# A change to a kernel

A Trainium2 kernel in Tile. Each change is traced through the code before it is run; then its result is given, and at the end why.

## The reference

~~~python
import numpy as np
def setup_inputs():
    batch, heads, seq, dim = (8, 12, 1024, 64)
    return {'Q': np.random.randn(batch, heads, seq, dim).astype(np.float32), 'K': np.random.randn(batch, heads, seq, dim).astype(np.float32), 'V': np.random.randn(batch, heads, seq, dim).astype(np.float32), 'stride': 64}
def reference(Q: np.ndarray, K: np.ndarray, V: np.ndarray, stride: int) -> np.ndarray:
    batch, heads, seq, dim = Q.shape
    scale = 1.0 / np.sqrt(dim)
    result = np.zeros_like(V)
    for i in range(seq):
        attend_positions = np.arange(0, seq, stride)
        q = Q[:, :, i:i + 1, :].copy()
        k = K[:, :, attend_positions, :].copy()
        v = V[:, :, attend_positions, :].copy()
        scores = np.einsum('bhqd,bhkd->bhqk', q, k) * scale
        weights = np.exp(scores - np.max(scores, axis=-1, keepdims=True))
        weights = weights / (np.sum(weights, axis=-1, keepdims=True) + 1e-10)
        result[:, :, i, :] = np.einsum('bhqk,bhkd->bhqd', weights, v)[:, :, 0, :]
    return result.astype(np.float32)
import numpy as _np_drawn
_drawn = setup_inputs
def setup_inputs():
    _np_drawn.random.seed(228257001)
    return _drawn()
~~~

## The kernel

This version passes the check below.

~~~python
import dataclasses
import math
from contextlib import ExitStack
import concourse.bass as bass
import concourse.tile as tile
from concourse import bass_utils, mybir
from concourse.masks import make_identity
from concourse._compat import with_exitstack
FP32 = mybir.dt.float32
BF16 = mybir.dt.bfloat16
I16 = mybir.dt.int16
I32 = mybir.dt.int32
AF = mybir.ActivationFunctionType
ALU = mybir.AluOpType
def _ap_with(ap: bass.AP, new_ap, extra_offset: int = 0) -> bass.AP:
    return dataclasses.replace(
        ap, ap=[list(p) for p in new_ap], offset=ap.offset + extra_offset
    )
def _copy(nc, out: bass.AP, in_: bass.AP):
    sides = [
        mybir.BassSymbolicTensorAccessPattern(
            ap=side.ap, dtype=side.dtype, bass_ap=side,
            is_dma=True, for_custom_bir_dma=True,
        )
        for side in (in_, out)
    ]
    return nc.sync.add_instruction(
        mybir.InstDMACopy(
            name=nc.get_next_instruction_name(), engine=mybir.EngineType.SP,
            ins=sides[:1], outs=sides[1:], queue="qSPDynamicHW",
            mode="Copy",
        )
    )
@with_exitstack
def kernel_body(
    ctx: ExitStack,
    tc: tile.TileContext,
    Q: bass.AP,
    K: bass.AP,
    V: bass.AP,
    stride: int,
    out: bass.AP,
):
    nc = tc.nc
    B, H, S, D = Q.shape
    NK = S // stride
    scale = 1.0 / math.sqrt(D)
    P = 128
    HG = 4
    NG = B * H // HG
    NC = NG // 2
    SD = S * D
    KW = P + NK
    assert B * H == NG * HG and S == 1024 and D == 64 and NK == 16
    QBUFS = 10
    OBUFS = 8
    const = ctx.enter_context(tc.tile_pool(name="const", bufs=1))
    qn_pool = ctx.enter_context(tc.tile_pool(name="qn", bufs=QBUFS))
    out_pool = ctx.enter_context(tc.tile_pool(name="outsb", bufs=OBUFS))
    qb_pool = ctx.enter_context(tc.tile_pool(name="qb", bufs=2))
    qt_pool = ctx.enter_context(tc.tile_pool(name="qt", bufs=2))
    rec_pool = ctx.enter_context(tc.tile_pool(name="rec", bufs=2))
    psum_sc = ctx.enter_context(tc.tile_pool(name="psc", bufs=2, space=bass.MemoryType.PSUM))
    psum_o = ctx.enter_context(tc.tile_pool(name="po", bufs=2, space=bass.MemoryType.PSUM))
    ctx.enter_context(tc.manual_schedule())
    k_raw = const.tile([P, NC, D], FP32, name="k_raw")
    v_raw = const.tile([P, NC, D], FP32, name="v_raw")
    kv_src = [[stride * D, P], [2 * HG * SD, NC], [1, D]]
    qn = {}
    def load(g):
        qn[g] = qn_pool.tile([P, 32 * D], FP32, name="qn", tag="qn")
        n = P if g < 2 else 32
        _copy(nc, qn[g], _ap_with(Q, [[HG * SD // n, n], [1, HG * SD // n]], g * HG * SD))
    nc.sync.dma_start(k_raw, _ap_with(K, kv_src))
    load(0)
    nc.sync.dma_start(v_raw, _ap_with(V, kv_src))
    for g in range(1, QBUFS):
        load(g)
    identity = const.tile([P, P], BF16, name="identity")
    make_identity(nc, identity)
    id_v = identity.rearrange("p (c b a k) -> p c b a k", c=2, b=2, a=2)
    perm_v = const.tile([P, 2, 2, 2, 2, NK], BF16, name="perm_v")
    iota_p = const.tile([P, 1], I16, name="iota_p")
    nc.gpsimd.iota(iota_p, pattern=[[0, 1]], base=0, channel_multiplier=1)
    col4 = const.tile([P, 4], I16, name="col4")
    nc.gpsimd.iota(col4, pattern=[[1, 4]], base=0, channel_multiplier=0)
    for c in range(2):
        for a in range(2):
            for e in range(2):
                nc.gpsimd.tensor_copy(
                    out=perm_v[:, c, a, :, e], in_=id_v[:, c, :, a]
                )
    k_t = const.tile([P, NG, 2, KW], BF16, name="k_t")
    nc.vector.memset(k_t[:, 0:8], 0.0)
    w_bufs = []
    for i in range(3):
        w = const.tile([P, 8, P], BF16, name=f"w{i}")
        nc.vector.memset(w, 0.0)
        w_bufs.append(w)
    nc.gpsimd.memset(k_t[:, 8:NG], 0.0)
    slot_i = const.tile([P, 1], I16, name="slot_i")
    nc.vector.tensor_scalar(
        out=slot_i, in0=iota_p, scalar1=4, scalar2=3,
        op0=ALU.logical_shift_right, op1=ALU.bitwise_and,
    )
    slot_f = const.tile([P, 1], FP32, name="slot_f")
    nc.vector.tensor_copy(out=slot_f, in_=slot_i)
    s_sel = const.tile([P, 4], BF16, name="s_sel")
    nc.vector.tensor_scalar(
        out=s_sel, in0=col4, scalar1=slot_f, scalar2=None, op0=ALU.is_equal
    )
    v_bufs = []
    for i in range(3):
        v = const.tile([P, 4 * D + 4], BF16, name=f"v{i}")
        nc.vector.tensor_copy(out=v[:, 4 * D :], in_=s_sel)
        v_bufs.append(v)
    mask = const.tile([P, 4, D], BF16, name="mask")
    nc.vector.tensor_copy(out=mask, in_=s_sel.unsqueeze(2).to_broadcast([P, 4, D]))
    k_bf = const.tile([P, NC, D], BF16, name="k_bf")
    k_r = const.tile([P, NC, D], BF16, name="k_r")
    v_bf = const.tile([P, NC, D], BF16, name="v_bf")
    v_rep = const.tile([P, NC, 2, D], BF16, name="v_rep")
    def key_rows(m):
        part = slice(4 * m, 4 * m + 4)
        nc.scalar.copy(k_bf[:, part], k_raw[:, part])
        nc.vector.transpose(
            k_r[:, part].rearrange("p n d -> p (n d)").bitcast(I32),
            k_bf[:, part].rearrange("p n d -> p (n d)").bitcast(I32),
        )
    def keys(m, c):
        for s in range(4):
            src, dst, col = 32 * (2 * c + s % 2), 32 * (2 * (s % 2) + s // 2), NK + 32 * s
            op = nc.vector.tensor_copy if m == 0 and s >= 2 else nc.scalar.copy
            op(
                k_t[dst : dst + 32, 8 * m + c : 8 * m + 8 : 2, :, col : col + NK],
                k_r[src : src + 32, 4 * m : 4 * m + 4].rearrange(
                    "p n (a k f) -> p a n f k", a=2, f=2
                )[:, s // 2],
            )
    def value_rows(n):
        for c in range(2):
            vp = psum_sc.tile([P, NC // 2, D], FP32, name="vp", tag="sc")
            nc.tensor.matmul(
                vp, lhsT=perm_v[:, c].rearrange("p a b e k -> p (a b e k)"),
                rhs=v_bf[:, 6 * n : 6 * n + 6], start=True, stop=True,
            )
            nc.vector.tensor_copy(out=v_rep[:, 6 * n : 6 * n + 6, c], in_=vp)
    qb, qt, wt, vb, rec, out_sb = {}, {}, {}, {}, {}, {}
    def values(g):
        vb[g] = v_bufs[g % 3]
        nc.gpsimd.tensor_tensor(
            out=vb[g][:, 0 : 4 * D].rearrange("p (s d) -> p s d", s=4), in0=mask,
            in1=v_rep[:, g // 2, g % 2].unsqueeze(1).to_broadcast([P, 4, D]),
            op=ALU.mult,
        )
    def cast(g):
        qb[g] = qb_pool.tile([P, 32 * D], BF16, name="qb", tag="qb")
        half = 16 * D
        nc.gpsimd.tensor_copy(out=qb[g][:, 0:half], in_=qn[g][:, 0:half])
        nc.scalar.copy(qb[g][:, half:], qn[g][:, half:])
    def transpose(g):
        qt[g] = qt_pool.tile([P, 32 * D], BF16, name="qt", tag="qt")
        nc.vector.transpose(qt[g].bitcast(I32), qb[g].bitcast(I32))
    def scores(g):
        sc = psum_sc.tile([P, 512], FP32, name="sc", tag="sc")
        q = qt[g]
        for e in range(2):
            for f in range(2):
                nc.tensor.matmul(
                    sc, lhsT=k_t[:, g, f, NK * (1 - e) : NK * (1 - e) + P],
                    rhs=_ap_with(
                        q, [q.ap[0], [D, 8], [16 * D, 2], [2, 32]],
                        extra_offset=8 * D * e + f,
                    ),
                    start=e + f == 0, stop=e + f == 2,
                )
        w = wt[g] = w_bufs[g % 3]
        for a in range(2):
            wa = w[64 * a : 64 * a + 64]
            nc.scalar.activation(
                out=_ap_with(wa, [wa.ap[0], [P, 8], [1, 2], [2, 32]], extra_offset=64 * a),
                in_=sc[64 * a : 64 * a + 64].rearrange("p (t x q) -> p t x q", t=8, x=2),
                func=AF.Exp, bias=0.0, scale=scale,
            )
    def outputs(g, c):
        if c == 0:
            out_sb[g] = out_pool.tile([P, 4, 8, D], FP32, name="out_sb", tag="out_sb")
            rec[g] = rec_pool.tile([P, 8, 4], FP32, name="rec", tag="rec")
        i0, n = ((0, 3), (3, 2), (5, 3))[c]
        ps = psum_o.tile([P, 3, 512], FP32, name="o_ps", tag="o")
        for i in range(n):
            nc.tensor.matmul(
                ps[:, i, 0 : 4 * D + 4], lhsT=wt[g][:, i0 + i], rhs=vb[g],
                start=True, stop=True,
            )
        r = rec[g][:, i0 : i0 + n]
        o = ps[:, 0:n, 0 : 4 * D].rearrange("p i (s d) -> p i s d", s=4)
        to = out_sb[g][:, :, i0 : i0 + n].rearrange("p s i d -> p i s d")
        by = r.unsqueeze(3).to_broadcast([P, n, 4, D])
        nc.vector.reciprocal(r, ps[:, 0:n, 4 * D : 4 * D + 4])
        if c < 2:
            nc.vector.tensor_tensor(out=to, in0=o, in1=by, op=ALU.mult)
        else:
            nc.scalar.copy(to, o)
            nc.gpsimd.tensor_tensor(out=to, in0=to, in1=by, op=ALU.mult)
    def store(g):
        o = out_sb[g]
        _copy(
            nc,
            _ap_with(out, [[16 * D, P], [2 * SD, 2], [1, 16 * D]], g * HG * SD),
            _ap_with(o, [o.ap[0], [1, 1], [1, 32 * D]]),
        )
    key_rows(0)
    keys(0, 0)
    cast(0)
    transpose(0)
    keys(0, 1)
    scores(0)
    cast(1)
    nc.vector.tensor_copy(out=v_bf, in_=v_raw)
    value_rows(0)
    values(0)
    values(1)
    transpose(1)
    cast(2)
    def ahead(g):
        if g + 2 < NG:
            transpose(g + 2)
        if g + 1 < NG:
            scores(g + 1)
        if g + 2 < NG:
            values(g + 2)
        if g + 3 < NG:
            cast(g + 3)
    for g in range(NG):
        if g > 0:
            ahead(g)
        for c in range(3):
            outputs(g, c)
        if g == 0:
            ahead(g)
        if g in (1, 5):
            key_rows(g // 4 + 1)
        if g in (2, 3, 6, 7):
            keys(g // 4 + 1, g % 4 - 2)
        if g == 4:
            value_rows(1)
        store(g)
        if g + QBUFS < NG:
            load(g + QBUFS)
_INS = ['Q', 'K', 'V', 'stride']
_OUTS = [((8, 12, 1024, 64), 'float32')]
_NUMBERS = {'stride': 64}
def kernel(**inputs):
    import numpy as _np
    import concourse.bacc as _bacc
    import concourse.tile as _tile
    from concourse import mybir as _mybir
    from concourse.bass_utils import run_bass_kernel_spmd as _run
    nc = _bacc.Bacc("TRN2", target_bir_lowering=False, num_devices=1)
    arrays, args = {}, []
    for name in _INS:
        if name in _NUMBERS:
            args.append(_NUMBERS[name])
            continue
        a = _np.ascontiguousarray(inputs[name])
        if a.dtype.kind in "iu":
            a = a.astype(_np.int64)
        arrays[f"in_{name}_dram"] = a
        args.append(nc.dram_tensor(f"in_{name}_dram", a.shape, _mybir.dt.from_np(a.dtype), kind="ExternalInput").ap())
    for i, (shape, dtype) in enumerate(_OUTS):
        dt = _mybir.dt.from_np(_np.dtype(dtype))
        args.append(nc.dram_tensor(f"out_{i}_dram", shape, dt, kind="ExternalOutput").ap())
    with _tile.TileContext(nc) as tc:
        kernel_body(tc, *args)
    r = _run(nc, [arrays], core_ids=[0])
    got = tuple(r.results[0][f"out_{i}_dram"] for i in range(len(_OUTS)))
    return got[0]
~~~

## The check

Each version is built for the chip and then run in the instruction-level simulator with its race detector on. The run must end, and the outputs must be finite and agree with the reference within bounds. A version can fail by a data race, a semaphore race, a deadlock, NaN or inf, wrong values, a read of memory that it has not written, or a refusal by the build. The simulator fills memory that was never written with NaN and refuses most reads of bytes that still belong to an earlier tile. Tile gives a tile its slot at its first write; tiles of one tag take their slots in the order in which the code first writes them, while other ready work may be reordered; a deadlock over slots is found when the kernel is built.

## Change 1, to the kernel above

~~~diff
--- before.py
+++ after.py
@@ -4,7 +4,6 @@
 import concourse.bass as bass
 import concourse.tile as tile
 from concourse import bass_utils, mybir
-from concourse.masks import make_identity
 from concourse._compat import with_exitstack
 FP32 = mybir.dt.float32
 BF16 = mybir.dt.bfloat16
@@ -31,6 +30,79 @@
             mode="Copy",
         )
     )
+class Program:
+    ENGINES = ("PE", "DVE", "ACT", "POOL", "SP")
+    def __init__(self, nc, tc):
+        self.nc, self.tc, self.ops = nc, tc, []
+        self.writer, self.readers = {}, {}
+    def op(self, engine, fn, reads=(), writes=(), after=(), lane=None):
+        i = len(self.ops)
+        deps, own = set(after), set()
+        for k in reads:
+            deps.add(self.writer.get(k))
+            own.add(self.writer.get(k))
+        for k in writes:
+            deps.update(self.readers.get(k, ()))
+            deps.add(self.writer.get(k))
+            own.add(self.writer.get(k))
+        deps.discard(None)
+        for k in reads:
+            self.readers.setdefault(k, []).append(i)
+        for k in writes:
+            self.writer[k], self.readers[k] = i, []
+        self.ops.append(dict(engine=engine, fn=fn, lane=lane or engine, deps=deps, own=own))
+        return i
+    def plan(self):
+        known = {e: {} for e in self.ENGINES}
+        before = {e: {} for e in self.ENGINES}
+        signals = set()
+        for i, o in enumerate(self.ops):
+            e, waits = o["engine"], []
+            for d in sorted(o["deps"], reverse=True):
+                p = self.ops[d]
+                if p["lane"] == e and (e == "PE" or d not in o["own"]):
+                    continue
+                if known[e].get(p["lane"], -1) >= d:
+                    continue
+                waits.append(d)
+                for k, v in p["done"].items():
+                    known[e][k] = max(known[e].get(k, -1), v)
+            o["waits"] = waits
+            signals.update(waits)
+            done = dict(known[e])
+            if o["lane"] == e:
+                for k, v in before[e].items():
+                    done[k] = max(done.get(k, -1), v)
+                before[e] = done
+            done[o["lane"]] = i
+            o["done"] = done
+        counts = {}
+        for i, o in enumerate(self.ops):
+            transfer = o["lane"] != o["engine"]
+            o["step"] = 16 if transfer else int(i in signals)
+            if o["step"]:
+                counts[o["lane"]] = counts.get(o["lane"], 0) + o["step"]
+            o["count"] = counts.get(o["lane"], 0)
+        return counts
+    def emit(self):
+        nc = self.nc
+        engines = {
+            "PE": nc.tensor, "DVE": nc.vector, "ACT": nc.scalar,
+            "POOL": nc.gpsimd, "SP": nc.sync,
+        }
+        counts = self.plan()
+        sems = {lane: self.tc.alloc_semaphore(f"at_{lane}") for lane in counts}
+        with self.tc.tile_critical(no_gpsimd_drain=True):
+            for o in self.ops:
+                for d in o["waits"]:
+                    p = self.ops[d]
+                    engines[o["engine"]].wait_ge(sems[p["lane"]], p["count"])
+                r = o["fn"]()
+                if o["step"]:
+                    r.then_inc(sems[o["lane"]], o["step"])
+            for lane, n in counts.items():
+                if lane.startswith("out"):
+                    nc.sync.wait_ge(sems[lane], n)
 @with_exitstack
 def kernel_body(
     ctx: ExitStack,
@@ -54,162 +126,188 @@
     assert B * H == NG * HG and S == 1024 and D == 64 and NK == 16
     QBUFS = 10
     OBUFS = 8
-    const = ctx.enter_context(tc.tile_pool(name="const", bufs=1))
-    qn_pool = ctx.enter_context(tc.tile_pool(name="qn", bufs=QBUFS))
-    out_pool = ctx.enter_context(tc.tile_pool(name="outsb", bufs=OBUFS))
-    qb_pool = ctx.enter_context(tc.tile_pool(name="qb", bufs=2))
-    qt_pool = ctx.enter_context(tc.tile_pool(name="qt", bufs=2))
-    rec_pool = ctx.enter_context(tc.tile_pool(name="rec", bufs=2))
-    psum_sc = ctx.enter_context(tc.tile_pool(name="psc", bufs=2, space=bass.MemoryType.PSUM))
-    psum_o = ctx.enter_context(tc.tile_pool(name="po", bufs=2, space=bass.MemoryType.PSUM))
-    ctx.enter_context(tc.manual_schedule())
-    k_raw = const.tile([P, NC, D], FP32, name="k_raw")
-    v_raw = const.tile([P, NC, D], FP32, name="v_raw")
+    sb = ctx.enter_context(tc.tile_pool(name="sb", bufs=1))
+    ps = ctx.enter_context(tc.tile_pool(name="ps", bufs=1, space=bass.MemoryType.PSUM))
+    k_raw = sb.tile([P, NC, D], FP32, name="k_raw")
+    v_raw = sb.tile([P, NC, D], FP32, name="v_raw")
+    qn = [sb.tile([P, 32 * D], FP32, name=f"qn{i}") for i in range(QBUFS)]
+    out_sb = [sb.tile([P, 4, 8, D], FP32, name=f"out_sb{i}") for i in range(OBUFS)]
+    qb = [sb.tile([P, 32 * D], BF16, name=f"qb{i}") for i in range(2)]
+    qt = [sb.tile([P, 32 * D], BF16, name=f"qt{i}") for i in range(2)]
+    rec = [sb.tile([P, 8, 4], FP32, name=f"rec{i}") for i in range(2)]
+    w_bufs = [sb.tile([P, 8, P], BF16, name=f"w{i}") for i in range(3)]
+    v_bufs = [sb.tile([P, 4 * D + 4], BF16, name=f"v{i}") for i in range(3)]
+    k_t = sb.tile([P, NG, 2, KW], BF16, name="k_t")
+    k_bf = sb.tile([P, NC, D], BF16, name="k_bf")
+    k_r = sb.tile([P, NC, D], BF16, name="k_r")
+    v_bf = sb.tile([P, NC, D], BF16, name="v_bf")
+    v_rep = sb.tile([P, NC, 2, D], BF16, name="v_rep")
+    identity = sb.tile([P, P], BF16, name="identity")
+    perm_v = sb.tile([P, 2, 2, 2, 2, NK], BF16, name="perm_v")
+    iota_p = sb.tile([P, 1], I16, name="iota_p")
+    col4 = sb.tile([P, 4], I16, name="col4")
+    slot_i = sb.tile([P, 1], I16, name="slot_i")
+    slot_f = sb.tile([P, 1], FP32, name="slot_f")
+    s_sel = sb.tile([P, 4], BF16, name="s_sel")
+    mask = sb.tile([P, 4, D], BF16, name="mask")
+    sc_ps = [ps.tile([P, 512], FP32, name=f"sc{i}") for i in range(2)]
+    o_ps = [ps.tile([P, 3, 512], FP32, name=f"o{i}") for i in range(2)]
+    prog = Program(nc, tc)
+    op = prog.op
+    sc_turn, o_turn = [0], [0]
+    def load(g):
+        n = P if g < 2 else 32
+        op("SP", lambda: _copy(
+            nc, qn[g % QBUFS],
+            _ap_with(Q, [[HG * SD // n, n], [1, HG * SD // n]], g * HG * SD),
+        ), writes=[f"qn{g % QBUFS}"], lane=f"q{g % QBUFS}")
     kv_src = [[stride * D, P], [2 * HG * SD, NC], [1, D]]
-    qn = {}
-    def load(g):
-        qn[g] = qn_pool.tile([P, 32 * D], FP32, name="qn", tag="qn")
-        n = P if g < 2 else 32
-        _copy(nc, qn[g], _ap_with(Q, [[HG * SD // n, n], [1, HG * SD // n]], g * HG * SD))
-    nc.sync.dma_start(k_raw, _ap_with(K, kv_src))
+    def load_rows(name, tile_, src):
+        op("SP", lambda: nc.sync.dma_start(tile_, _ap_with(src, kv_src)),
+           writes=[name], lane=name)
+    load_rows("k_raw", k_raw, K)
     load(0)
-    nc.sync.dma_start(v_raw, _ap_with(V, kv_src))
+    load_rows("v_raw", v_raw, V)
     for g in range(1, QBUFS):
         load(g)
-    identity = const.tile([P, P], BF16, name="identity")
-    make_identity(nc, identity)
+    op("POOL", lambda: nc.gpsimd.iota(iota_p, pattern=[[0, 1]], base=0, channel_multiplier=1),
+       writes=["iota_p"])
+    op("POOL", lambda: nc.gpsimd.iota(col4, pattern=[[1, 4]], base=0, channel_multiplier=0),
+       writes=["col4"])
+    op("POOL", lambda: nc.gpsimd.memset(identity, 0.0), writes=["identity"])
+    op("POOL", lambda: nc.gpsimd.affine_select(
+        out=identity, in_=identity, compare_op=ALU.not_equal, fill=1.0, base=0,
+        pattern=[[-1, P]], channel_multiplier=1,
+    ), reads=["identity"], writes=["identity"])
     id_v = identity.rearrange("p (c b a k) -> p c b a k", c=2, b=2, a=2)
-    perm_v = const.tile([P, 2, 2, 2, 2, NK], BF16, name="perm_v")
-    iota_p = const.tile([P, 1], I16, name="iota_p")
-    nc.gpsimd.iota(iota_p, pattern=[[0, 1]], base=0, channel_multiplier=1)
-    col4 = const.tile([P, 4], I16, name="col4")
-    nc.gpsimd.iota(col4, pattern=[[1, 4]], base=0, channel_multiplier=0)
     for c in range(2):
         for a in range(2):
             for e in range(2):
-                nc.gpsimd.tensor_copy(
+                op("POOL", lambda c=c, a=a, e=e: nc.gpsimd.tensor_copy(
                     out=perm_v[:, c, a, :, e], in_=id_v[:, c, :, a]
-                )
-    k_t = const.tile([P, NG, 2, KW], BF16, name="k_t")
-    nc.vector.memset(k_t[:, 0:8], 0.0)
-    w_bufs = []
+                ), reads=["identity"], writes=[f"perm{c}{a}{e}"])
+    op("DVE", lambda: nc.vector.memset(k_t[:, 0:8], 0.0),
+       writes=[f"k_t0{c}{s}" for c in range(2) for s in range(4)])
     for i in range(3):
-        w = const.tile([P, 8, P], BF16, name=f"w{i}")
-        nc.vector.memset(w, 0.0)
-        w_bufs.append(w)
-    nc.gpsimd.memset(k_t[:, 8:NG], 0.0)
-    slot_i = const.tile([P, 1], I16, name="slot_i")
-    nc.vector.tensor_scalar(
+        op("DVE", lambda i=i: nc.vector.memset(w_bufs[i], 0.0), writes=[f"w{i}{a}" for a in range(2)])
+    op("POOL", lambda: nc.gpsimd.memset(k_t[:, 8:NG], 0.0),
+       writes=[f"k_t{m}{c}{s}" for m in (1, 2) for c in range(2) for s in range(4)])
+    op("DVE", lambda: nc.vector.tensor_scalar(
         out=slot_i, in0=iota_p, scalar1=4, scalar2=3,
         op0=ALU.logical_shift_right, op1=ALU.bitwise_and,
-    )
-    slot_f = const.tile([P, 1], FP32, name="slot_f")
-    nc.vector.tensor_copy(out=slot_f, in_=slot_i)
-    s_sel = const.tile([P, 4], BF16, name="s_sel")
-    nc.vector.tensor_scalar(
+    ), reads=["iota_p"], writes=["slot_i"])
+    op("DVE", lambda: nc.vector.tensor_copy(out=slot_f, in_=slot_i), reads=["slot_i"], writes=["slot_f"])
+    op("DVE", lambda: nc.vector.tensor_scalar(
         out=s_sel, in0=col4, scalar1=slot_f, scalar2=None, op0=ALU.is_equal
-    )
-    v_bufs = []
+    ), reads=["col4", "slot_f"], writes=["s_sel"])
     for i in range(3):
-        v = const.tile([P, 4 * D + 4], BF16, name=f"v{i}")
-        nc.vector.tensor_copy(out=v[:, 4 * D :], in_=s_sel)
-        v_bufs.append(v)
-    mask = const.tile([P, 4, D], BF16, name="mask")
-    nc.vector.tensor_copy(out=mask, in_=s_sel.unsqueeze(2).to_broadcast([P, 4, D]))
-    k_bf = const.tile([P, NC, D], BF16, name="k_bf")
-    k_r = const.tile([P, NC, D], BF16, name="k_r")
-    v_bf = const.tile([P, NC, D], BF16, name="v_bf")
-    v_rep = const.tile([P, NC, 2, D], BF16, name="v_rep")
+        op("DVE", lambda i=i: nc.vector.tensor_copy(out=v_bufs[i][:, 4 * D :], in_=s_sel),
+           reads=["s_sel"], writes=[f"v{i}s"])
+    op("DVE", lambda: nc.vector.tensor_copy(
+        out=mask, in_=s_sel.unsqueeze(2).to_broadcast([P, 4, D])
+    ), reads=["s_sel"], writes=["mask"])
     def key_rows(m):
         part = slice(4 * m, 4 * m + 4)
-        nc.scalar.copy(k_bf[:, part], k_raw[:, part])
-        nc.vector.transpose(
+        op("ACT", lambda: nc.scalar.copy(k_bf[:, part], k_raw[:, part]),
+           reads=["k_raw"], writes=[f"k_bf{m}"])
+        op("DVE", lambda: nc.vector.transpose(
             k_r[:, part].rearrange("p n d -> p (n d)").bitcast(I32),
             k_bf[:, part].rearrange("p n d -> p (n d)").bitcast(I32),
-        )
+        ), reads=[f"k_bf{m}"], writes=[f"k_r{m}"])
     def keys(m, c):
         for s in range(4):
             src, dst, col = 32 * (2 * c + s % 2), 32 * (2 * (s % 2) + s // 2), NK + 32 * s
-            op = nc.vector.tensor_copy if m == 0 and s >= 2 else nc.scalar.copy
-            op(
+            e, fn = ("DVE", nc.vector.tensor_copy) if m == 0 and s >= 2 else ("ACT", nc.scalar.copy)
+            op(e, lambda fn=fn, s=s, src=src, dst=dst, col=col: fn(
                 k_t[dst : dst + 32, 8 * m + c : 8 * m + 8 : 2, :, col : col + NK],
                 k_r[src : src + 32, 4 * m : 4 * m + 4].rearrange(
                     "p n (a k f) -> p a n f k", a=2, f=2
                 )[:, s // 2],
-            )
+            ), reads=[f"k_r{m}"], writes=[f"k_t{m}{c}{s}"])
+    def sc_buf():
+        sc_turn[0] += 1
+        return sc_turn[0] % 2
     def value_rows(n):
         for c in range(2):
-            vp = psum_sc.tile([P, NC // 2, D], FP32, name="vp", tag="sc")
-            nc.tensor.matmul(
+            b = sc_buf()
+            vp = sc_ps[b][:, 0 : NC // 2 * D].rearrange("p (n d) -> p n d", d=D)
+            op("PE", lambda vp=vp, c=c: nc.tensor.matmul(
                 vp, lhsT=perm_v[:, c].rearrange("p a b e k -> p (a b e k)"),
                 rhs=v_bf[:, 6 * n : 6 * n + 6], start=True, stop=True,
-            )
-            nc.vector.tensor_copy(out=v_rep[:, 6 * n : 6 * n + 6, c], in_=vp)
-    qb, qt, wt, vb, rec, out_sb = {}, {}, {}, {}, {}, {}
+            ), reads=["v_bf"] + [f"perm{c}{a}{e}" for a in range(2) for e in range(2)],
+               writes=[f"sc{b}0", f"sc{b}1"])
+            op("DVE", lambda vp=vp, c=c: nc.vector.tensor_copy(
+                out=v_rep[:, 6 * n : 6 * n + 6, c], in_=vp
+            ), reads=[f"sc{b}0", f"sc{b}1"], writes=[f"v_rep{n}{c}"])
     def values(g):
-        vb[g] = v_bufs[g % 3]
-        nc.gpsimd.tensor_tensor(
-            out=vb[g][:, 0 : 4 * D].rearrange("p (s d) -> p s d", s=4), in0=mask,
+        v = v_bufs[g % 3]
+        op("POOL", lambda: nc.gpsimd.tensor_tensor(
+            out=v[:, 0 : 4 * D].rearrange("p (s d) -> p s d", s=4), in0=mask,
             in1=v_rep[:, g // 2, g % 2].unsqueeze(1).to_broadcast([P, 4, D]),
             op=ALU.mult,
-        )
+        ), reads=["mask", f"v_rep{g // 12}{g % 2}"], writes=[f"v{g % 3}"])
+    half = 16 * D
     def cast(g):
-        qb[g] = qb_pool.tile([P, 32 * D], BF16, name="qb", tag="qb")
-        half = 16 * D
-        nc.gpsimd.tensor_copy(out=qb[g][:, 0:half], in_=qn[g][:, 0:half])
-        nc.scalar.copy(qb[g][:, half:], qn[g][:, half:])
+        q, b = qn[g % QBUFS], qb[g % 2]
+        op("POOL", lambda: nc.gpsimd.tensor_copy(out=b[:, 0:half], in_=q[:, 0:half]),
+           reads=[f"qn{g % QBUFS}"], writes=[f"qb{g % 2}0"])
+        op("ACT", lambda: nc.scalar.copy(b[:, half:], q[:, half:]),
+           reads=[f"qn{g % QBUFS}"], writes=[f"qb{g % 2}1"])
     def transpose(g):
-        qt[g] = qt_pool.tile([P, 32 * D], BF16, name="qt", tag="qt")
-        nc.vector.transpose(qt[g].bitcast(I32), qb[g].bitcast(I32))
+        op("DVE", lambda: nc.vector.transpose(qt[g % 2].bitcast(I32), qb[g % 2].bitcast(I32)),
+           reads=[f"qb{g % 2}0", f"qb{g % 2}1"], writes=[f"qt{g % 2}"])
     def scores(g):
-        sc = psum_sc.tile([P, 512], FP32, name="sc", tag="sc")
-        q = qt[g]
+        s = sc_buf()
+        sc, q, w = sc_ps[s], qt[g % 2], w_bufs[g % 3]
         for e in range(2):
             for f in range(2):
-                nc.tensor.matmul(
+                op("PE", lambda e=e, f=f: nc.tensor.matmul(
                     sc, lhsT=k_t[:, g, f, NK * (1 - e) : NK * (1 - e) + P],
                     rhs=_ap_with(
                         q, [q.ap[0], [D, 8], [16 * D, 2], [2, 32]],
                         extra_offset=8 * D * e + f,
                     ),
                     start=e + f == 0, stop=e + f == 2,
-                )
-        w = wt[g] = w_bufs[g % 3]
+                ), reads=[f"qt{g % 2}"] + [f"k_t{g // 8}{g % 2}{i}" for i in range(4)],
+                   writes=[f"sc{s}0", f"sc{s}1"])
         for a in range(2):
             wa = w[64 * a : 64 * a + 64]
-            nc.scalar.activation(
+            op("ACT", lambda a=a, wa=wa: nc.scalar.activation(
                 out=_ap_with(wa, [wa.ap[0], [P, 8], [1, 2], [2, 32]], extra_offset=64 * a),
                 in_=sc[64 * a : 64 * a + 64].rearrange("p (t x q) -> p t x q", t=8, x=2),
                 func=AF.Exp, bias=0.0, scale=scale,
-            )
+            ), reads=[f"sc{s}{a}"], writes=[f"w{g % 3}{a}"])
     def outputs(g, c):
-        if c == 0:
-            out_sb[g] = out_pool.tile([P, 4, 8, D], FP32, name="out_sb", tag="out_sb")
-            rec[g] = rec_pool.tile([P, 8, 4], FP32, name="rec", tag="rec")
         i0, n = ((0, 3), (3, 2), (5, 3))[c]
-        ps = psum_o.tile([P, 3, 512], FP32, name="o_ps", tag="o")
+        t = o_turn[0] % 2
+        o_turn[0] += 1
+        o_buf, o_key, to_key = o_ps[t], f"o{t}", f"out{g % OBUFS}{c}"
+        w, v, slot = w_bufs[g % 3], v_bufs[g % 3], out_sb[g % OBUFS]
         for i in range(n):
-            nc.tensor.matmul(
-                ps[:, i, 0 : 4 * D + 4], lhsT=wt[g][:, i0 + i], rhs=vb[g],
-                start=True, stop=True,
-            )
-        r = rec[g][:, i0 : i0 + n]
-        o = ps[:, 0:n, 0 : 4 * D].rearrange("p i (s d) -> p i s d", s=4)
-        to = out_sb[g][:, :, i0 : i0 + n].rearrange("p s i d -> p i s d")
+            op("PE", lambda i=i: nc.tensor.matmul(
+                o_buf[:, i, 0 : 4 * D + 4], lhsT=w[:, i0 + i], rhs=v, start=True, stop=True,
+            ), reads=[f"w{g % 3}0", f"w{g % 3}1", f"v{g % 3}", f"v{g % 3}s"], writes=[o_key])
+        r = rec[g % 2][:, i0 : i0 + n]
+        o = o_buf[:, 0:n, 0 : 4 * D].rearrange("p i (s d) -> p i s d", s=4)
+        to = slot[:, :, i0 : i0 + n].rearrange("p s i d -> p i s d")
         by = r.unsqueeze(3).to_broadcast([P, n, 4, D])
-        nc.vector.reciprocal(r, ps[:, 0:n, 4 * D : 4 * D + 4])
+        r_key = f"rec{g % 2}{c}"
+        sums = op("DVE", lambda: nc.vector.reciprocal(r, o_buf[:, 0:n, 4 * D : 4 * D + 4]),
+                  reads=[o_key], writes=[r_key])
         if c < 2:
-            nc.vector.tensor_tensor(out=to, in0=o, in1=by, op=ALU.mult)
+            op("DVE", lambda: nc.vector.tensor_tensor(out=to, in0=o, in1=by, op=ALU.mult),
+               reads=[o_key, r_key], writes=[to_key])
         else:
-            nc.scalar.copy(to, o)
-            nc.gpsimd.tensor_tensor(out=to, in0=to, in1=by, op=ALU.mult)
+            op("ACT", lambda: nc.scalar.copy(to, o), reads=[o_key], writes=[to_key], after=[sums])
+            op("POOL", lambda: nc.gpsimd.tensor_tensor(out=to, in0=to, in1=by, op=ALU.mult),
+               reads=[to_key, r_key], writes=[to_key])
     def store(g):
-        o = out_sb[g]
-        _copy(
+        o = out_sb[g % OBUFS]
+        op("SP", lambda: _copy(
             nc,
             _ap_with(out, [[16 * D, P], [2 * SD, 2], [1, 16 * D]], g * HG * SD),
             _ap_with(o, [o.ap[0], [1, 1], [1, 32 * D]]),
-        )
+        ), reads=[f"out{g % OBUFS}{c}" for c in range(3)], lane=f"out{g % OBUFS}")
     key_rows(0)
     keys(0, 0)
     cast(0)
@@ -217,7 +315,7 @@
     keys(0, 1)
     scores(0)
     cast(1)
-    nc.vector.tensor_copy(out=v_bf, in_=v_raw)
+    op("DVE", lambda: nc.vector.tensor_copy(out=v_bf, in_=v_raw), reads=["v_raw"], writes=["v_bf"])
     value_rows(0)
     values(0)
     values(1)
@@ -248,6 +346,7 @@
         store(g)
         if g + QBUFS < NG:
             load(g + QBUFS)
+    prog.emit()
 _INS = ['Q', 'K', 'V', 'stride']
 _OUTS = [((8, 12, 1024, 64), 'float32')]
 _NUMBERS = {'stride': 64}
~~~

### Trace

1. Hunks in order.
   - The `make_identity` import goes.
   - Class `Program` arrives: string-keyed dependencies, `plan`, and `emit` inside `tile_critical`.
   - The pools become `sb` and `ps`, each `bufs=1`, with named tiles.
   - Loads go on lanes `q0..q9`, `k_raw` and `v_raw`.
   - The identity is built by `memset` and `affine_select`; constants, `k_t`, `w` and `v` are wrapped in `op`.
   - `key_rows`, `keys`, `value_rows`, `values`, `cast`, `transpose`, `scores`, `outputs` and `store` are wrapped in `op`.
   - The `v_bf` copy is wrapped, and `prog.emit()` ends the body.

2. Does `op` miss an edge? For reads it adds the last writer. For writes it adds all readers since the last write plus the last writer. A read-and-write op (`affine_select`, key `identity`) collects dependencies before registering itself, so it cannot depend on itself. Readers are cleared only on a write that has itself depended on them. Closed.

3. Is the same-engine skip safe? `if p["lane"] == e and (e == "PE" or d not in o["own"]): continue` drops same-engine WAR, and everything PE to PE. RAW and WAW on DVE, ACT and POOL are in `own` and get a wait. The Vector page of the Trainium skill warns that DRAIN does not make a same-engine read-after-write safe; `slot_i` to `slot_f`, and `reciprocal` to `tensor_tensor` through `r_key`, are both in `own`, so both wait. POOL `identity` to perm copies waits too, which meets the Q7 warning. PE never reads what PE wrote, and the PSUM page says its writes land in issue order. Closed for RAW, WAW and PE to PE.

4. Is the transitive pruning sound? `done` for an engine op merges what its engine had waited for, what earlier ops of that lane imply, and its own index. DVE and ACT queues are strict FIFO, and a POOL op completes only when all eight cores finish it, each core having finished its share of earlier ops. A DMA's `done` holds only `known[SP]` at issue plus its own index; it omits other DMAs on SP, correctly, since those do not complete in order.

5. Semaphore values. An engine lane counts 1 per op in `signals`; every waited `d` is added there, so its `count` includes its own step. A DMA lane steps 16. In `q0`, load(0) reaches 16. load(10) writes `qn0` and depends on the cast(0) readers on POOL and ACT, whose `done` carries load(0), so it issues after 16 and reaches 32; load(20) reaches 48. Could a wait for 16 be met by mixed increments? Never two transfers of one `q` lane are in flight. On `out0`, store(8) waits for POOL and DVE writes whose chains waited for store(0). The lanes number 10+8+2+4 = 24, few against the 256 on the core, of which some are reserved. The final waits cover every `out` lane at 48.

6. Store's dependency on c=0 and c=1 output. store(0) waits for the POOL multiply of c=2, whose `done` carries the c=2 `reciprocal` on DVE. That lies after both earlier `tensor_tensor` ops in DVE order, so they are complete. Closed by FIFO.

7. PSUM. `sc0` and `sc1` take one 2 KiB bank each; `o0` and `o1` take three each: 8 banks. Could ACT's copy meet DVE's reciprocal in one bank? `after=[sums]` makes ACT wait for that reciprocal, and the next DVE op on that buffer follows a PE write that waits for ACT. With three pieces per group `o_turn` alternates 0,1,0 then 1,0,1; each first matmul depends on the last readers. For `sc`, scores(0) takes buffer 1, value_rows(0) takes 0 and 1, scores(1) takes 0; the matmul into 1 writes `sc10` and `sc11`, so it waits for both Exp reads. The `vp` slice is 6*64 = 384 fp32, within one bank.

8. Do the keys cover the bytes read?
   - scores(g) reads `k_t{g//8}{g%2}` for four `s`; keys(m,c) writes `8m+c : 8m+8 : 2`, the same parity. Zero columns come from the memset, on which each copy depends. Group 8 is first scored at g=7, keys(1,0) having run at g=2; group 16 at g=15, after g=6.
   - values(g) reads `v_rep{g//12}{g%2}`; index g//2 lies in part (g//2)//6 = g//12. values(12) comes at g=10, value_rows(1) at g=4.
   - `v{i}s` and `v{i}` are separate columns; matmuls read both keys.
   - `w{i}{a}` is memset under both halves, then Exp fills its half; matmuls read both.

9. Rotations. Trip g=1: transpose(3) writes `qt1`, whose readers scores(1) are recorded from ahead(0). scores(2) writes `w2`, fresh after its memset. values(3) writes `v0`, read by outputs(0). cast(4) writes `qb0`, read by transpose(2). Middle, g=12: values(14) writes `v2`, read by outputs(11); load(22) refills `qn2`, cast(12) long recorded. `rec0` c=2 is rewritten only after the POOL reader of two groups before. g=23: `ahead` does nothing, outputs then store(23) on `out7`. Closed.

10. Late binding of lambdas. Loops use defaults: `c=c, a=a, e=e`, `i=i`, `vp=vp, c=c`, `fn=fn, s=s, ...`, `e=e, f=f`, `a=a, wa=wa`. The other captures are function locals, created per call (`g`, `n`, `part`, `o_buf`, `to`, `by`). The local name `s` in `scores` is not rebound before emission. Closed.

11. Deadlock? Every wait names an earlier op in one total order, each engine emits in that order, and engine increments attach to the op itself. SP's store(g) precedes load(g+10), but cast(g+10) comes later in the order. No cycle.

12. Space and legality. Tiles have the former counts in SBUF: `qn` 81920, `out_sb` 65536, `qb`+`qt` 16384, `k_t` 13824, all else about 23 KiB: near 196 KiB against about 208. Names such as `w0`, `qn3` are distinct, as the passing code relied on with `name=f"w{i}"` in a `bufs=1` pool. POOL's operands are all SBUF: its c=2 multiply reads `to` and `rec`. No DVE op pairs SBUF inputs in different quadrants. `affine_select` with `not_equal` and fill 1.0 keeps zeros off the diagonal and puts ones on it. What `add_instruction` returns to `then_inc` is not printed.

13. Forecast: no unordered access, mixed semaphore wait or unwritten read was found. The riskiest access is ACT's `nc.scalar.copy(to, o)` in a bank that DVE also reads, closed by `after=[sums]`. What remains is builder behaviour inside the critical section.

Verdict before the run: it passes the check (chance of passing: 87 in 100).

### Result

The version passed the check.

## Why change 1 passed

A near version failed with a data race:

~~~text
PsumBankConflict: PSUM bank conflict (core 0): Activation READ(o0_108) and the earlier DVE READ(o0_108) both use PSUM bank 2, partitions 0-31, and nothing orders them: the earlier instruction is DVE instruction #26 and engine Activation is only synchronized with DVE instructions through #23.
Prior Instruction I-230 : DVE Reciprocal wait:S[at_PE]>=6 out=[dt.float32@rec0_85_set+20:[[32, 128], [1, 12]]] in=[dt.float32@o0_108_set+256:[[1536, 128], [512, 3], [1, 4]]]  update:S[at_DVE]++1
[cut]
~~~

From that version to this one:

~~~diff
--- before.py
+++ after.py
@@ -187,5 +187,4 @@
                     out=perm_v[:, c, a, :, e], in_=id_v[:, c, :, a]
                 ), reads=["identity"], writes=[f"perm{c}{a}{e}"])
-    first = range(8)
     op("DVE", lambda: nc.vector.memset(k_t[:, 0:8], 0.0),
        writes=[f"k_t0{c}{s}" for c in range(2) for s in range(4)])
@@ -294,11 +293,11 @@
         by = r.unsqueeze(3).to_broadcast([P, n, 4, D])
         r_key = f"rec{g % 2}{c}"
-        op("DVE", lambda: nc.vector.reciprocal(r, o_buf[:, 0:n, 4 * D : 4 * D + 4]),
-           reads=[o_key], writes=[r_key])
+        sums = op("DVE", lambda: nc.vector.reciprocal(r, o_buf[:, 0:n, 4 * D : 4 * D + 4]),
+                  reads=[o_key], writes=[r_key])
         if c < 2:
             op("DVE", lambda: nc.vector.tensor_tensor(out=to, in0=o, in1=by, op=ALU.mult),
                reads=[o_key, r_key], writes=[to_key])
         else:
-            op("ACT", lambda: nc.scalar.copy(to, o), reads=[o_key], writes=[to_key])
+            op("ACT", lambda: nc.scalar.copy(to, o), reads=[o_key], writes=[to_key], after=[sums])
             op("POOL", lambda: nc.gpsimd.tensor_tensor(out=to, in0=to, in1=by, op=ALU.mult),
                reads=[to_key, r_key], writes=[to_key])
~~~

The place where the near version breaks is the third piece of a group, where DVE and ACT both read one PSUM buffer: `nc.vector.reciprocal(r, o_buf[...])` and `nc.scalar.copy(to, o)`. In `op`, a read adds only `self.writer.get(k)`, so two readers of `o_key` get no edge between them. The ACT copy also does not read `r_key`. Nothing but the matmuls then holds either read back from the other.

`sums = op("DVE", ...)` with `after=[sums]` puts the reciprocal into the copy's `deps`. It is on another lane, so `plan` emits a wait unless ACT already knows of it.

Apart from an unused line `first = range(8)`, the near version differs only in lacking those two pieces. Its message names Activation READ(o0_108) against DVE Reciprocal, with an output of 12 values at `rec0` offset 20. That is `i0 = 5`, `n = 3`: the third piece of a group that uses `rec0`. ACT was synchronized with DVE only through #23, and the reciprocal is #26.

The deciding rule is in the PSUM page of the Trainium skill: two engines on one bank and quadrant collide, reads against reads included. The message applies the same rule to bank 2, partitions 0-31.

The same two reads stand in the original kernel. There Tile itself serialized two engines on one bank; the hand-built `Program` tracks keys, not banks.

The trace in hindsight. Step 7 decided it: it asked whether ACT's copy could meet DVE's reciprocal in one bank and closed that with `after=[sums]`, the very line whose absence fails the near version. Step 12 left open what `add_instruction` returns to `then_inc`, since that is not printed; the pass settles that it works in this build. The pass also settles, for the build and the simulator, that the tiles, near 196 KiB by the trace's count, fit in SBUF, and that the operands of `affine_select` are right. Behaviour on a chip is not run.

To carry over. When Tile's own ordering is replaced by a hand-written dependency tracker, check every PSUM bank that two engines read: a tracker that orders readers only after the writer leaves the two reads free to collide.
